# A change to a kernel

A Trainium2 kernel in raw Bass. Each change is traced through the code before it is run; then its result is given, and at the end why.

## The inputs

From the reference program:

~~~python
D_MODEL = 1024
BATCH = 1
SEQ = 1024
DEPTH = 2
GRID_W = 64
CTX_LEN = 256
N_MIXERS = 3
N_MOD = 6
EPS = 1e-6
F32 = jnp.float32
GLA_HEADS = 4
GLA_DK = D_MODEL // 2
GLA_DV = D_MODEL
GLA_HK = GLA_DK // GLA_HEADS
GLA_HV = GLA_DV // GLA_HEADS
GLA_GATE_RANK = 16
GLA_TAU = 16.0
GLA_CHUNK = 64
GLA_IN = 2 * GLA_DK + 2 * GLA_DV
MLA_HEADS = 8
MLA_NOPE = 128
MLA_ROPE = 64
MLA_QK = MLA_NOPE + MLA_ROPE
MLA_V = 128
MLA_Q_RANK = 256
MLA_KV_RANK = 128
MLA_IN = MLA_Q_RANK + MLA_KV_RANK + MLA_ROPE
MLA_QBLOCK = 128
ROPE_THETA = 10000.0
SSM_INNER = 2 * D_MODEL
SSM_HEADDIM = 64
SSM_HEADS = SSM_INNER // SSM_HEADDIM
SSM_STATE = 128
SSM_GROUPS = 4
SSM_CONV = 3
SSM_CHUNK = 64
SSM_BC = SSM_GROUPS * SSM_STATE
SSM_XBC = SSM_INNER + 2 * SSM_BC
SSM_IN = SSM_INNER + SSM_XBC + 2 * SSM_HEADS
FFN_HIDDEN = 2816
FFN_CONV = 3
N_GLA = len(range(0, DEPTH, N_MIXERS))
N_MLA = len(range(1, DEPTH, N_MIXERS))
N_SSM = len(range(2, DEPTH, N_MIXERS))
~~~

The reference program's inputs, by name, type and shape:

~~~text
x: float32 [1, 1024, 1024]
c: float32 [1, 1024]
ctx: float32 [1, 256, 1024]
c_ctx: float32 [1024]
ada_w: float32 [2, 1024, 6144]
ada_b: float32 [2, 6144]
norm_mix_w: float32 [2, 1024]
norm_ffn_w: float32 [2, 1024]
ffn_w_up: float32 [2, 1024, 5632]
ffn_conv_w: float32 [2, 3, 5632]
ffn_conv_b: float32 [2, 5632]
ffn_w_down: float32 [2, 2816, 1024]
gla_w_in: float32 [1, 1024, 3072]
gla_w_g1: float32 [1, 2, 1024, 16]
gla_w_g2: float32 [1, 2, 16, 512]
gla_b_g: float32 [1, 2, 512]
gla_norm_w: float32 [1, 256]
gla_w_out: float32 [1, 1024, 1024]
mla_w_in: float32 [1, 1024, 448]
mla_q_a_norm: float32 [1, 256]
mla_w_uq: float32 [1, 256, 1536]
mla_kv_a_norm: float32 [1, 128]
mla_w_ukv: float32 [1, 128, 2048]
mla_q_norm: float32 [1, 192]
mla_k_norm: float32 [1, 192]
mla_w_out: float32 [1, 1024, 1024]
ssm_w_in: float32 [0, 1024, 5184]
ssm_conv_w: float32 [0, 3, 3072]
ssm_conv_b: float32 [0, 3072]
ssm_dt_bias: float32 [0, 2, 32]
ssm_a_log: float32 [0, 2, 32]
ssm_d: float32 [0, 32]
ssm_norm_w: float32 [0, 2048]
ssm_w_out: float32 [0, 2048, 1024]
~~~

## The kernel

This version passes the check below. Parts that the changes do not touch are left out, as marked.

~~~python
import itertools
from contextlib import ExitStack, contextmanager
import numpy as np
import concourse.bass as bass
from concourse import mybir
F32 = mybir.dt.float32
F32R = mybir.dt.float32r
ACT = mybir.ActivationFunctionType
ALU = mybir.AluOpType
AX = mybir.AxisListType
P = 128
D = 1024
KD = D // P
CTX, SEQ = 256, 1024
T = CTX + SEQ
NT = T // P
EPS = 1e-6
BANK = 512
KB = 1024
GH, GDK, GDV = 4, 128, 256
# ... lines 21 to 27 left out
PICKS = 1 + LEVELS - COARSE + 1
# ... lines 29 to 37 left out
BOTH_SEQ = ((0, CTX, 1), (CTX, T, 0))
# ... lines 39 to 44 left out
    def __init__(self, nc, ctx):
        self.nc, self.ctx, self.n = nc, ctx, 0
        self.stage_sems = []
        self.ps = ctx.enter_context(nc.psum_tensor("ps", [P, 8, BANK], F32))
        self.psf = self.ps[:, :, :].rearrange("p b n -> p (b n)")
        self.total = self.at("squares_total", 218, [P, T])
    def at(self, name, kb, shape, dt=F32):
        self.n += 1
        return self.nc.alloc_sbuf_tensor_at(f"{name}_{self.n}", shape, dt, offset=int(kb * KB))
    def sem(self, name):
        self.n += 1
        self.stage_sems.append(self.nc.alloc_semaphore(name=f"{name}_{self.n}"))
        return self.stage_sems[-1]
# ... lines 58 to 64 left out
    def sems(self, *names):
        return [self.sem(n) for n in names]
# ... lines 67 to 69 left out
    def __init__(self, c, adaw_d):
        self.c, self.adaw_d = c, adaw_d
        c.mod = c.at("mod", 17, [P, 96, 2])
        c.normw = c.at("normw", 17.75, [P, 4, KD])
        c.ones = c.at("ones", 18, [P, P])
        c.ident = c.at("ident", 18.5, [P, P])
        c.eps = c.at("eps", 19, [P, 1])
        c.q_scale = c.at("q_scale", 20.5, [P, 2 * GH])
        self.cond = c.at("cond", 91, [P, 2, D])
        self.bias = c.at("adab", 99, [P, 96])
# ... lines 80 to 84 left out
        raw = c.at("adaw_first", 101, [P, self.FIRST, D])
        junk = c.at("adaw_product", 211, [P, 2, D])
        column = c.at("cond_column", 219, [P, KD, 2])
        bias_in, cond_in, column_in, consts_in, cond_set, column_set, multiplied, mod_set, eps_set = c.sems(
            "adab_in", "cond_in", "column_in", "consts_in", "cond_set", "column_set", "mod_multiplied", "mod_set",
            "eps_set")
        x_in = [c.sem(f"x_in{k}") for k in range(KD)]
        w_in = [c.sem(f"adaw_in{n}") for n in range(self.FIRST)]
        on_pe = len(self.ON_PE)
        sums = c.psf[:, 4 * BANK:4 * BANK + 2 * on_pe].rearrange("p (n j) -> p n j", j=2)
        @block.sync
        def _(sp):
            sp.dma_start(self.cond[:, :, :], cond_d.broadcast_to([P, 2, D])).then_inc(cond_in, 16)
            sp.dma_start(column[:, :, :], column_d).then_inc(column_in, 16)
            sp.dma_start(self.bias[:, :], adab_d).then_inc(bias_in, 16)
            for n in range(self.FIRST):
                source = turned_d[self.ON_PE.index(n)] if n in self.ON_PE else self.adaw_d[n]
                sp.dma_start(raw[:, n, :], source).then_inc(w_in[n], 16)
        @block.scalar
        def _(act):
            for k in range(KD):
                act.dma_start(x[:, k, :], x_d[:, k, :]).then_inc(x_in[k], 16)
                if k == 0:
                    for dst, src in ((c.ones[:, :], ones_d[0]), (c.normw[:, :, :], normw_d),
                                     (c.ident[:, :], ones_d[1])):
                        act.dma_start(dst, src).then_inc(consts_in, 16)
            act.wait_ge(cond_in, 16)
            act.activation(self.cond[:, :, :], self.cond[:, :, :], ACT.Silu).then_inc(cond_set, 1)
            act.wait_ge(column_in, 16)
            act.activation(column[:, :, :], column[:, :, :], ACT.Silu).then_inc(column_set, 1)
# ... lines 115 to 149 left out
    def later(self, block, blocks, conds, slots, kb, junk, tiles, opened=None):
        c = self.c
        raw = c.at("adaw_ring", kb, [P, slots, D])
        w_in = [c.sem(f"adaw_ring{s}") for s in range(slots)]
        mod_set = c.sem("mod_set")
        ends = list(itertools.accumulate(len(conds(n)) for n in blocks))
        def load(sp, tile):
            if tile == 0 and opened is not None:
                sp.wait_ge(*opened)
            for i in range(tile * len(blocks) // tiles, (tile + 1) * len(blocks) // tiles):
                if i >= slots:
                    sp.wait_ge(mod_set, ends[i - slots])
                sp.dma_start(raw[:, i % slots, :], self.adaw_d[blocks[i]]).then_inc(w_in[i % slots], 16)
        @block.vector
        def _(dve):
            done = 0
            for i, n in enumerate(blocks):
                dve.wait_ge(w_in[i % slots], 16 * (i // slots + 1))
                for j in conds(n):
                    if done:
                        dve.wait_ge(mod_set, done)
                    self.dot(dve, raw[:, i % slots, :], n, j, junk).then_inc(mod_set, 1)
                    done += 1
        return load, (mod_set, ends[-1])
def normalise(c, block, layer, which, x, h_hi, h_lo, kb, first, seqs, total=None, x_in=None, consts_in=None,
# ... lines 175 to 181 left out
        total = c.at("total", kb + 20, [P, T])
    rstd = c.at("rstd", kb + 25, [P, T])
    gain = c.at("gain", 20.75, [P, KD, 2])
    gain_set, squared, added, summed, logged, rstd_set, scaled, hi_set, low_first, lo_set = c.sems(
        "gain_set", "squared", "added", "summed", "logged", "rstd_set", "scaled", "hi_set", "low_first",
        "lo_set")
# ... lines 188 to 192 left out
    def root(a, b):
        return rstd[:, a:b] if b <= CTX else latent_rstd[:, a - CTX:b - CTX]
# ... lines 195 to 221 left out
    def _(dve):
# ... lines 223 to 234 left out
        def scale(k):
            if k >= 3:
                dve.wait_ge(lo_set, k - 2)
                if ns > 1:
                    dve.wait_ge(low_first, k - 2)
            for a, b, j in seqs:
                dve.scalar_tensor_tensor(wide[:, k % 3, a:b], x[:, k, a:b], gain[:, k, j:j + 1], root(a, b),
                                         ALU.mult, ALU.mult).then_inc(scaled, 1)
# ... lines 243 to 245 left out
        for k in range(KD):
            if k + 1 < KD:
                scale(k + 1)
            for q, (a, b, j) in enumerate(seqs):
                dve.wait_ge(hi_set, ns * k + q + 1)
                low = dve.scalar_tensor_tensor(h_lo[:, k, a:b], wide[:, k % 3, a:b], c.mod[:, base + k, j:j + 1],
# ... lines 252 to 254 left out
    def _(pe):
        if x_in is not None:
            pe.wait_ge(consts_in, 48)
            for k in range(KD):
                pe.wait_ge(squared, k + 1)
# ... lines 260 to 265 left out
        if summing:
            pe.wait_ge(added, KD)
        for t, m in groups:
            mm = pe.matmul(c.psf[:, pad + t - first:pad + t - first + m], c.ones[:, :], total[:, t:t + m],
                           start=True, stop=True)
        mm.then_inc(summed, 1)
    return lo_set
def weight_tiles(c, kb, kt):
    return (c.at("w_raw", kb, [P, 2, kt, P]), c.at("w_hi", kb + kt, [P, 2, kt, P], F32R),
            c.at("w_lo", kb + 2 * kt, [P, 2, kt, P], F32R))
def place_weights(c, block, w_d, kb, kt, freed):
    raw, w_hi, w_lo = weight_tiles(c, kb, kt)
    w_in, hi_set, split = c.sems("placed_in", "placed_hi_set", "placed_split")
    @block.sync
    def _(sp):
        sp.wait_ge(*freed)
        sp.dma_start(raw[:, :, :, :], w_d[0:2].rearrange("s p k n -> p s k n")).then_inc(w_in, 16)
    @block.gpsimd
    def _(pool):
        pool.wait_ge(w_in, 16)
        for s in range(2):
            pool.tensor_scalar(w_hi[:, s, :, :], raw[:, s, :, :], 1.0, 1.0, ALU.mult, ALU.mult
                               ).then_inc(hi_set, 1)
            pool.wait_ge(hi_set, s + 1)
            pool.tensor_tensor(w_lo[:, s, :, :], raw[:, s, :, :], w_hi[:, s, :, :].bitcast(F32),
# ... lines 291 to 297 stand in the diff
        "w_hi_set", "w_split", "tile_done", "tile_read", "squared", "squares_added")
    copied = [c.sem(f"copied{s}") for s in range(2)]
    spilled = c.sem("spilled")
    span = slice(groups[0][0], T)
    w_in = [c.sem(f"w_in{s}") for s in range(2)]
    n, pad = sum(m for _, m in groups), lead(groups)
    @block.sync
    def _(sp):
        if load_more is not None:
            for m in range(tiles):
                sp.wait_ge(split, m + 1)
                sp.dma_start(raw[:, m % 2, :, :], w_d[m]).then_inc(w_in[m % 2], 16)
                if m:
# ... lines 311 to 317 stand in the diff
        if beside is not None and on == "scalar":
            sp.dma_start(*beside).then_inc(copied[0], 16)
            sp.wait_ge(copied[0], 16)
# ... lines 321 to 326 stand in the diff
                pool.wait_ge(done, i * 2 + s + 1)
                pool.nop(nofuse=True)
                pool.tensor_scalar(w_hi[:, s, :, :], raw[:, s, :, :], 1.0, 1.0, ALU.mult,
                                   ALU.mult).then_inc(hi_set, 1)
                pool.wait_ge(hi_set, i * 2 + (s + 1 - 2 * have))
                pool.tensor_tensor(w_lo[:, s, :, :], raw[:, s, :, :],
                                   w_hi[:, s, :, :].bitcast(F32), ALU.subtract).then_inc(split, 1)
    @block.tensor
    def _(pe):
        pe.sem_inc(done, 2)
# ... lines 337 to 350 left out
        if tokens is not None:
            turn, finished, value = tokens
# ... lines 353 to 436 left out
    raw = c.at("wg1", kb, [P, KD, 64])
    w_hi = c.at("wg1_hi", kb + 2, [P, KD, 64], F32R)
    w_lo = c.at("wg1_lo", kb + 4, [P, KD, 64], F32R)
    w_in, hi_set, split = c.sems("wg1_in", "wg1_hi_set", "wg1_split")
    @block.scalar
    def _(act):
        act.dma_start(raw[:, :, :], wg1_d).then_inc(w_in, 16)
    @block.gpsimd
    def _(pool):
        pool.wait_ge(w_in, 16)
        pool.tensor_scalar(w_hi[:, :, :], raw[:, :, :], 1.0, 1.0, ALU.mult, ALU.mult).then_inc(hi_set, 1)
        pool.wait_ge(hi_set, 1)
        pool.tensor_tensor(w_lo[:, :, :], raw[:, :, :], w_hi[:, :, :].bitcast(F32),
                           ALU.subtract).then_inc(split, 1)
    return w_hi, w_lo, split
def gla_low_rank(c, block, weights, h_hi, h_lo, g1, psum_read):
    w_hi, w_lo, split = weights
    pad = lead(ALL)
    done, ones_set, read = c.sems("g1_done", "g1_ones", "g1_read")
    @block.gpsimd
    def _(pool):
        pool.memset(g1[:, :], 1.0).then_inc(ones_set, 1)
    @block.tensor
    def _(pe):
        pe.wait_ge(split, 1)
        pe.wait_ge(*psum_read)
        for t, m in ALL:
            for k in range(KD):
                for a, b in split_passes(w_hi, w_lo, h_hi, h_lo):
                    mm = pe.matmul(c.psf[0:64, pad + t:pad + t + m], a[:, k, :], b[:, k, t:t + m],
                                   start=(k == 0 and a is w_hi and b is h_hi),
                                   stop=(k == KD - 1 and a is w_lo))
        mm.then_inc(done, 1)
    @block.scalar
    def _(act):
        act.wait_ge(done, 1)
        act.wait_ge(ones_set, 1)
        for q in (0, 32):
            act.activation(g1[q:q + RANK, :], c.psf[q:q + RANK, pad:pad + T], ACT.Copy).then_inc(read, 1)
def first_value_weights(c, block, wvr_d, w_read, ring_read):
    W = 256
    raw = c.at("wvr_raw", 61, [P, 2, KD, W])
    w_hi = c.at("wvr_hi", 181, [P, 2, KD, W], F32R)
    w_lo = c.at("wvr_lo", 197, [P, 2, KD, W], F32R)
    w_in, hi_set, split = c.sems("wvr0_in", "wvr0_hi_set", "wvr0_split")
    @block.sync
    def _(sp):
        sp.wait_ge(*w_read)
        sp.dma_start(raw[:, 0, :, :], wvr_d[0]).then_inc(w_in, 16)
    @block.gpsimd
    def _(pool):
        pool.wait_ge(w_in, 16)
        pool.wait_ge(*ring_read)
        pool.tensor_scalar(w_hi[:, 0, :, :], raw[:, 0, :, :], 1.0, 1.0, ALU.mult, ALU.mult).then_inc(hi_set, 1)
        pool.wait_ge(hi_set, 1)
        pool.tensor_tensor(w_lo[:, 0, :, :], raw[:, 0, :, :], w_hi[:, 0, :, :].bitcast(F32),
                           ALU.subtract).then_inc(split, 1)
    return raw, w_hi, w_lo
class ScanGates:
    def __init__(self, c):
        W = GH * GDK
        self.tree_raw = c.at("tree_raw", 71, [P, 2 * NBLK * P])
        self.tree = c.at("tree", 61, [P, 2, NBLK * P], F32R)
        self.lg_hi = c.at("lg_hi", 181, [P, 2, W], F32R)
        self.lg_lo = c.at("lg_lo", 185, [P, 2, W], F32R)
        self.x = c.at("gate", 197, [P, W])
        self.lg = c.at("lg", 199, [P, W])
        self.w2 = c.at("w2", 201, [64, W])
        self.g1s = c.at("g1_chunk", 19.25, [64, P])
def gla_values(c, wvr_d, vr_d, h_hi, h_lo, modulate, weights, gates, g1, w2_d, tree_d):
    nc, W, RING = c.nc, 256, 5
    tiles = 2 * D // W
    raw, w_hi, w_lo = weights
    out = c.at("vr_out", 218, [P, RING, W])
    hi_set, split, done, read, small, tree_set = c.sems("wvr_hi_set", "wvr_split", "vr_done", "vr_read", "w2_in",
                                                        "tree_set")
    w_in = [c.sem(f"wvr_in{s}") for s in range(2)]
    stored = [c.sem(f"vr_stored{q}") for q in range(RING)]
    g1_copied, gate_done, gate_read, neg_set, exp_set, log_set, lg_set, lgh_set, lg_split = c.sems(
        "g1_copied", "gate_done", "gate_read", "neg_set", "exp_set", "log_set", "lg_set", "lgh_set", "lg_split")
# ... lines 517 to 521 left out
    with c.stage() as block:
        load_more, modulated = modulate.later(block, range(48, 96), lambda n: (0, 1) if n < 64 else (0,), 3, 77,
                                              c.psf[:, 6 * BANK:8 * BANK], tiles)
# ... lines 525 to 585 left out
        def _(act):
# ... lines 587 to 628 left out
            for q in range(RING):
                act.wait_ge(stored[q], (2 * NT // RING * (tiles // 2) + 1) * 16)
        @block.vector
        def _(dve):
            for d in range(2):
# ... lines 634 to 638 left out
                dve.wait_ge(log_set, d + 1)
                dve.scalar_tensor_tensor(gates.lg[:, :], gates.x[:, :], 0.0, gates.lg[:, :], ALU.min,
                                         ALU.subtract).then_inc(lg_set, 1)
# ... lines 642 to 648 stand in the diff
    state = c.at("state", 157, [P, U, GDV])
    e = c.at("decay", 165, [P, 2, NBLK * P])
    w2 = c.at("w2", 175, [64, GH * GDK])
    decayed_log = c.at("gate_log", 177, [P, GH * GDK])
    att = c.at("att", 205, [P, 2, 2, P])
    kt = c.at("k_turned", 179, [P, 2, P])
# ... lines 655 to 660 stand in the diff
        "w2_in", "mask_in", "v_first", "v_rest", "g1_copied", "gate_done", "abs_set", "exp_set", "log_set", "lg_set",
        "lgh_set", "lg_split", "e_done", "e_set", "q_set", "fade_set", "k_set", "tree_done", "turned", "kt_set",
        "cleared", "picked", "o_done", "o_added", "ks_done", "s_set")
    E_PS, TREE_PS, DIAG_PS, O_PS, KS_PS, GATE_PS = 0, 2 * BANK, 4 * BANK, 5 * BANK, 6 * BANK, 7 * BANK
    TURN_PS = DIAG_PS + P
# ... lines 666 to 668 left out
    def ends(s):
        return isinstance(s, int) and s == NT - 1
    def steps(eng, body, unrolled=False):
# ... lines 672 to 686 left out
    with c.stage() as block:
        @block.sync
        def _(sp):
            sp.dma_start(mask[:, :, :], mask_d).then_inc(mask_in, 16)
# ... lines 691 to 696 stand in the diff
                for u in range(U):
                    d, h = divmod(u, GH)
                    pool.wait_ge(e_set, s * U + (u + 1))
                    pool.wait_ge(turned, s * U + (u + 1))
                    for lo, hi in zip(PARTS, PARTS[1:]):
                        pool.tensor_tensor(
# ... lines 703 to 705 left out
                            ALU.mult).then_inc(k_set, 1)
            steps(pool, body)
        @block.tensor
        def _(pe):
# ... lines 710 to 728 left out
            def products(s, u, chunk):
                d, h = divmod(u, GH)
                raw = slice(h, h + 1), slice(GH + h, GH + h + 1)
                query, key = (qk[:, at, bass.ds(chunk[d] * P, P)][:, 0, :] for at in raw)
# ... lines 733 to 804 left out
        def _(act):
# ... lines 806 to 827 left out
            def gate_log(s, d):
                act.wait_ge(abs_set, s * 2 + (d + 1))
                act.activation(decayed_log[:, :], decayed_log[:, :], ACT.Exp, scale=-1.0).then_inc(exp_set, 1)
                act.wait_ge(exp_set, s * 2 + (d + 1))
                act.activation(decayed_log[:, :], decayed_log[:, :], ACT.Ln, bias=1.0).then_inc(log_set, 1)
            def gate_high(s, d):
                act.wait_ge(lg_set, s * 2 + (d + 1))
                if not begins(s):
                    act.wait_ge(e_done, s * U + (d * GH - GH))
                act.activation(lg_hi[:, d, :], gate_ps, ACT.Copy).then_inc(lgh_set, 1)
            def decay(s, u):
                act.wait_ge(e_done, s * U + (u + 1))
                if not begins(s) or u >= 2:
                    act.wait_ge(q_set, s * U + (u - 1))
                    act.wait_ge(fade_set, s * U + (u - 1))
# ... lines 843 to 848 stand in the diff
            act.sem_inc(log_set, 2)
            act.sem_inc(lgh_set, 2)
            decay(0, 0)
# ... lines 852 to 866 stand in the diff
                        keep_output(s + (-1), U - 1, prev)
                    if nxt and u in (1, 5):
                        gate_input(s + 1, u // 4, nxt)
                    if nxt and u in (2, 6):
                        gate_size(s + 1, u // 4)
                    if nxt and u in (3, 7):
                        gate_log(s + 1, u // 4)
                    if nxt and u == 4:
# ... lines 875 to 880 stand in the diff
            dve.sem_inc(o_added, 1)
            dve.sem_inc(lg_set, 2)
            dve.sem_inc(lg_split, 2)
# ... lines 884 to 894 left out
            def query(s, u, chunk):
                d, h = divmod(u, GH)
                dve.wait_ge(e_set, s * U + (u + 1))
                if u >= 4 or not begins(s):
                    dve.wait_ge(o_done, s * U + (u - 1))
                dve.tensor_tensor(
                    qd[:, u % 4, :].rearrange("p (b t) -> p b t", t=P),
                    e[:, u % 2, CUM * P:NQUERY * P].rearrange("p (b t) -> p b t", t=P),
                    qk[:, h, bass.ds(chunk[d] * P, P)].unsqueeze(1).broadcast_to([P, NQUERY, P]), ALU.mult
                ).then_inc(q_set, 1)
# ... lines 905 to 918 left out
            def update(s, u, chunk, fresh):
                d, h = divmod(u, GH)
                if not fresh:
                    oc = o[:, bass.ds(chunk[d], 1), h * GDV:(h + 1) * GDV]
                    dve.wait_ge(o_done, s * U + (u + 3))
                    dve.wait_ge(o_added, s * U + 1)
                    dve.tensor_tensor(oc, c.psf[:, O_PS:O_PS + GDV].unsqueeze(1), oc, ALU.add
                                      ).then_inc(o_added, 1)
                dve.wait_ge(ks_done, s * U + (u + 3))
                dve.wait_ge(s_set, s * U + U)
                dve.wait_ge(fade_set, s * U + (u + 1))
                dve.scalar_tensor_tensor(state[:, u, :], state[:, u, :], fade[:, u % 4:u % 4 + 1],
                                         c.psf[:, KS_PS:KS_PS + GDV], ALU.mult, ALU.add
                                         ).then_inc(s_set, 1)
# ... lines 933 to 945 stand in the diff
                        update(s + (-1), U - 1, prev, prev_fresh)
                    if nxt and u in (3, 7):
                        gate_sum(s + 1, u // 4)
                    if nxt and u == 4:
                        gate_low(s + 1, 0)
                    if prev and u == 0:
# ... lines 952 to 1046 stand in the diff
PRODUCTS = (0, 1, 2, 4, 3, 5, 6)
DOWN = (1, 6, 5, 0, 2, 3, 4)
TO = (("11",), ("21",), ("21", "22"), ("11",), ("21",), ("22",), ("12",))
ONTO = (4, 5, 6)
# ... lines 1051 to 1058 left out
def block_ffn(c, block, layer, resid, first, seqs, wup_d, conv_d, wdn_d, blocks_d, spill_d, out_d, squares):
# ... lines 1060 to 1068 left out
    low = c.at("x_low", 141, [P, KD, T], F32R)
# ... lines 1070 to 1078 left out
    raw = c.at("up_raw", 181, [P, 2, KD, P])
    s1, s2, s4 = (c.at(f"w_sum{q}", kb, [P, HK, P]) for q, kb in ((1, 189), (2, 191), (4, 215)))
    w_hi = [c.at(f"w_hi{q}", 193 + 4 * q, [P, HK, P], F32R) for q in range(RING)]
    w_lo = [c.at(f"w_lo{q}", 195 + 4 * q, [P, HK, P], F32R) for q in range(RING)]
    y = c.at("conv", 205, [P, 2, n])
    sq = c.at("resid_sq", 205, [P, HK, W])
# ... lines 1085 to 1095 left out
    (small, gain_set, summed, logged, rstd_set, scaled, scaled1, shifted, differed, x_hi_set, x_split) = c.sems(
        "small", "gain_set", "summed", "logged", "rstd_set", "scaled", "scaled1", "shifted", "differed",
        "x_hi_set", "x_split")
# ... lines 1099 to 1117 left out
        at = V0 if half else G0
        return c.psf[:, at:at + n]
    late = u(1)
# ... lines 1121 to 1128 left out
    def units(eng, body, end=FT):
# ... lines 1130 to 1135 left out
    def down_steps(eng, q, body, head, after=None):
# ... lines 1137 to 1195 left out
        def load(q, k, ring):
            sp.dma_start(d_raw[ring][:, :], blocks_d[DOWN[q], k]).then_inc(d_in[ring], 16)
# ... lines 1198 to 1336 left out
        for at, m in pieces(V0, n):
# ... lines 1338 to 1435 left out
        def high(pos, k, source, bias):
            name = PRODUCTS[pos]
            if bias is None:
                act.activation(x_hi[name][:, k, :], source[:, k, :], ACT.Copy).then_inc(x_hi_set, 1)
            else:
                act.activation(x_hi[name][:, k, :], source[:, k, :], ACT.Identity, bias=bias
                               ).then_inc(x_hi_set, 1)
# ... lines 1443 to 1518 left out
        ready = (None, None, s3_set, None, s2_set, s1_set, s4_set)
# ... lines 1520 to 1597 left out
        def scale(k, half):
            at, end = first + half * W, first + half * W + W
            for a, b, j in seqs:
                a, b = max(a, at), min(b, end)
                if a < b:
                    dve.scalar_tensor_tensor(resid[:, k, a:b], resid[:, k, a:b], gain[:, k, j:j + 1],
                                             late[:, a - first:b - first], ALU.mult, ALU.mult
                                             ).then_inc(scaled1 if half else scaled, 1)
# ... lines 1606 to 1784 left out
        def _(sp):
            for dst, src in pairs:
                sp.dma_start(dst, src).then_inc(done, 16)
            sp.wait_ge(done, 16 * len(pairs))
def gla_layer(c, a, x0):
    h_hi = c.at("h0_hi", 101, [P, KD, T], F32R)
    h_lo = c.at("h0_lo", 141, [P, KD, T], F32R)
    qk = c.at("qk", 21, [P, 2 * GH, T])
    g1 = c.at("g1", 213, [64, T])
    def keep(act, m, ps):
        return act.activation(qk[:, bass.ds(m, 1), :], ps.unsqueeze(1), ACT.Copy,
                              scale=c.q_scale[:, bass.ds(m, 1)])
    modulate = Modulation(c, a["adaw"])
    with c.stage() as block:
# ... lines 1799 to 1801 left out
        ready = normalise(c, block, 0, 0, x0, h_hi, h_lo, 181, 0, BOTH_SEQ, None, x_in, consts_in, eps_set, multiply)
        load_more, modulated = modulate.later(block, range(16, 48), lambda n: (0, 1), 4, 181,
                                              c.psf[:, 6 * BANK:8 * BANK], 2 * GH, (ready, KD))
        psum_read, split = project(c, block, a["wqk"], 2 * GH, KD, h_hi, h_lo, ALL, 61, keep, ready=ready,
                                   load_more=load_more)
        gla_low_rank(c, block, low_rank, h_hi, h_lo, g1, psum_read)
        weights = first_value_weights(c, block, a["wvr"], split, modulated)
    gates = ScanGates(c)
# ... lines 1810 to 1826 stand in the diff
    def evacuate(dve, m, ps):
        for a, b, j in seqs:
            r = resid[:, bass.ds(m, 1), a:b]
            last = dve.scalar_tensor_tensor(
                r, ps[:, a - first:b - first].unsqueeze(1),
                c.mod[:, bass.ds(m + (layer * 48 + 2 * KD), 1), j:j + 1], r, ALU.mult, ALU.add)
            if b < T:
# ... lines 1834 to 1840 stand in the diff
                  a[f"blocks{layer}"], a[f"spill{layer}"], out_d, squares=out_d is None)
KEYS = ((0, 512), (512, 512), (1024, 256))
def mla_constants(c, block, a):
    qa, kva = c.at("qa", 213, [P, 2]), c.at("kva", 213.25, [P, 1])
    fold, half = c.at("fold", 212, [P, P]), c.at("half", 212.5, [P, P])
    norms, rope = c.at("qk_norms", 20, [P, 4]), c.at("rope", 206, [P, T])
    consts_in = c.sem("consts_in")
    @block.sync
    def _(sp):
        pairs = ((qa[:, :], a["qa"]), (kva[:, :], a["kva"]), (norms[:, 0:2], a["qn"]), (norms[:, 2:4], a["kn"]),
                 (half[:, :], a["eye"][2]), (fold[:, :], a["eye"][3]), (rope[:, :], a["rope"]))
        for dst, src in pairs:
            sp.dma_start(dst, src).then_inc(consts_in, 16)
        sp.wait_ge(consts_in, 16 * len(pairs))
    return qa, kva, norms, half, fold, rope
def mla_latents(c, block, raw, cq_hi, cq_lo, ckv, ckv_hi, ckv_lo, k_pe, pe_sq, consts):
    nc = c.nc
    sq = c.at("sq", 21, [P, 4, T])
    total = c.at("total", 41, [P, 2, T])
    rstd = c.at("rstd", 51, [P, 2, T])
    full = c.at("full", 61, [P, 2, T])
    turn = c.at("turn", 71, [P, T])
    qa, kva, norms, half, fold, rope = consts
    squared, summed, logged, rstd_set, full_set, hi_set, lo_set, rotated, folded, copied = c.sems(
# ... lines 1865 to 1869 left out
    def _(act):
        for j in range(4):
            act.activation(sq[:, j, :], raw[:, j, :], ACT.Square).then_inc(squared, 1)
        for n, (at, width) in enumerate(((A, Q_RANK), (B, P))):
            act.wait_ge(summed, n + 1)
            act.activation(total[:, n, :], c.psf[:, at:at + T], ACT.Ln, scale=1.0 / width,
                           bias=c.eps[:, :]).then_inc(logged, 1)
# ... lines 1877 to 1925 left out
PREPARE = {0: (("w", 0),), 5: (("k", 0),), 6: (("k", 1),), 7: (("k", 2),), 8: (("k_sum", 0),),
# ... lines 1927 to 1934 left out
def attention(c, block, a, cq_hi, cq_lo, ckv, ckv_hi, ckv_lo, k_pe, pe_sq, rope, norms, o2, latents):
# ... lines 1936 to 1952 left out
    sq = c.at("k_sq", 176, [P, T])
# ... lines 1954 to 1962 left out
    MAX, NEG, SUM, INV, LOG, QR = range(6)
# ... lines 1964 to 1971 left out
    (s_done, max_set, neg_set, p_set, inv_set, normed, turned, pth_set, ptl_set, pv_done, o_set) = c.sems(
        "s_done", "max_set", "neg_set", "p_set", "inv_set", "normed", "turned", "pth_set", "ptl_set",
        "pv_done", "o_set")
# ... lines 1975 to 1986 left out
    squared = [piece for steps in PREPARE.values() for piece in steps if piece[0] in ("q", "q_pe")]
# ... lines 1988 to 2000 left out
        def load(h, slot):
            sp.dma_start(wk[:, :], a["wukv"][h, :, 0:P]).then_inc(wk_in, 16)
            sp.dma_start(wq[:, :, :], a["wuq"][h]).then_inc(wq_in, 16)
            if begins(h):
                sp.wait_ge(*rope_read)
            else:
                sp.wait_ge(piece_done, (h - 1) * NP + number("v", 0) + 1)
            sp.dma_start(wv[:, slot, :], a["wukv"][h, :, P:2 * P]).then_inc(wv_in, 16)
# ... lines 2009 to 2388 left out
    raw = c.at("latents", 101, [P, 4, T])
# ... lines 2390 to 2392 left out
        ready = normalise(c, block, 1, 0, resid, h_hi, h_lo, 101, 0, BOTH_SEQ, c.total)
# ... lines 2394 to 2408 left out
        placed = place_weights(c, block, a["wmo"], 181, KD, pieces)
    y_hi = c.at("y1_hi", 53, [P, KD, T], F32R)
    y_lo = c.at("y1_lo", 93, [P, KD, T], F32R)
    with c.stage() as block:
        ready = split_outputs(c, block, o2, y_hi, y_lo)
# ... lines 2414 to 2416 left out
    hi_set, lo_set = c.sems("y_hi_set", "y_lo_set")
    @block.scalar
    def _(act):
        for k in range(MH):
            act.activation(y_hi[:, k, CTX:T], o2[:, k, :], ACT.Copy).then_inc(hi_set, 1)
    @block.vector
    def _(dve):
        for k in range(MH):
            dve.wait_ge(hi_set, k + 1)
            dve.tensor_tensor(y_lo[:, k, CTX:T], o2[:, k, :], y_hi[:, k, CTX:T].bitcast(F32), ALU.subtract
                              ).then_inc(lo_set, 1)
# ... lines 2428 to 2432 left out
        resid = gla_layer(c, a, x0)
# ... lines 2434 to 2439 left out
    mask = np.zeros((2, P, PICKS, P), np.float32)
# ... lines 2441 to 2443 left out
        low, high = np.minimum(t, edge), np.maximum(t, edge)
# ... lines 2445 to 2453 left out
    mask[1] = mask[0][::-1, :, ::-1]
# ... lines 2455 to 2459 left out
    at = np.arange(SEQ)
# ... lines 2461 to 2476 left out
def lay_out(i):
    i = {k: np.asarray(v) for k, v in i.items()}
    tokens = np.concatenate([i["ctx"][0], i["x"][0]])
# ... lines 2480 to 2490 left out
    half = np.zeros((P, P), np.float32)
# ... lines 2492 to 2498 left out
    g1 = np.zeros((D, 64), np.float32)
    w2 = np.zeros((64, dk), np.float32)
    for d in range(2):
        g1[:, 32 * d:32 * d + RANK] = i["gla_w_g1"][0, d]
        w2[32 * d:32 * d + RANK] = i["gla_w_g2"][0, d]
        w2[32 * d + RANK] = i["gla_b_g"][0, d]
# ... lines 2505 to 2511 stand in the diff
        a[f"up{n}"] = tiles_of(up, P)
        taps = np.concatenate([i["ffn_conv_w"][n], i["ffn_conv_b"][n][None]])
        a[f"conv{n}"] = np.ascontiguousarray(
# ... lines 2515 to 2531 left out
def kernel(**inputs):
# ... lines 2533 to 2536 left out
    drams = {k: nc.dram_tensor(f"in_{k}", v.shape, F32, kind="ExternalInput").ap()
             for k, v in arrays.items()}
    drams["vr"] = nc.dram_tensor("vr", (NT, P, 2 * D), F32).ap()
    drams["spill"] = nc.dram_tensor("spill", (P, KD, SEQ), F32).ap()
    drams["spill0"] = nc.dram_tensor("spill0", (P, KD, T), F32).ap()
    drams["blocks0"] = nc.dram_tensor("blocks0", (7, PAIRS, P, T // 2), F32).ap()
    drams["spill1"] = nc.dram_tensor("spill1", (P, KD, SEQ), F32).ap()
    drams["blocks1"] = nc.dram_tensor("blocks1", (7, PAIRS, P, SEQ // 2), F32).ap()
# ... lines 2545 to 2549 left out
~~~

## The check

Each version is built for the chip and then run in the instruction-level simulator with its race detector on. The run must end, and the outputs must be finite and agree with the reference within bounds. A version can fail by a data race, a semaphore race, a deadlock, NaN or inf, wrong values, a read of memory that it has not written, or a refusal by the build. The simulator fills memory that was never written with NaN and refuses most reads of bytes that still belong to an earlier tile.

## Change 1, to the kernel above

~~~diff
--- before.py
+++ after.py
@@ -291,7 +291,7 @@
                                ALU.subtract).then_inc(split, 1)
     return raw, w_hi, w_lo
 def project(c, block, w_d, tiles, kt, x_hi, x_lo, groups, kb, evacuate, on="scalar", beside=None,
-            squares=None, ready=None, tokens=None, load_more=None, placed=None, spill=None):
+            squares=None, ready=None, tokens=None, load_more=None, placed=None, spill=None, loaded=False):
     raw, w_hi, w_lo = placed or weight_tiles(c, kb, kt)
     have = 0 if placed is None else 1
     hi_set, split, done, read, squared, summed = c.sems(
@@ -311,7 +311,7 @@
                     load_more(sp, m - 1)
             load_more(sp, tiles - 1)
             return
-        with sp.Fori(have, tiles // 2, 1) as i:
+        with sp.Fori(1 if loaded else have, tiles // 2, 1) as i:
             for s in range(2):
                 sp.wait_ge(split, i * 2 + s + 1)
                 sp.dma_start(raw[:, s, :, :], w_d[i * 2 + s]).then_inc(w_in[s], 16)
@@ -321,6 +321,9 @@
     @block.gpsimd
     def _(pool):
         pool.sem_inc(split, 2 + 2 * have)
+        if loaded:
+            for s in range(2):
+                pool.sem_inc(w_in[s], 16)
         with pool.Fori(have, tiles // 2, 1) as i:
             for s in range(2):
                 pool.wait_ge(w_in[s], (i + (1 - have)) * 16)
@@ -642,7 +645,7 @@
                 dve.wait_ge(lgh_set, d + 1)
                 dve.tensor_tensor(gates.lg_lo[:, d, :], gates.lg[:, :], gates.lg_hi[:, d, :].bitcast(F32),
                                   ALU.subtract).then_inc(lg_split, 1)
-def gla_scan(c, qk, v, o, g1, gates, mask_d, w2_d, vr_d):
+def gla_scan(c, qk, v, o, g1, gates, mask_d, w2_d, vr_d, norm, wgo_d):
     nc, U = c.nc, 2 * GH
     tree, g1s, lg_hi, lg_lo = gates.tree, gates.g1s, gates.lg_hi, gates.lg_lo
     mask = c.at("mask", 151, [P, 2, PICKS * P])
@@ -655,6 +658,10 @@
     qd = c.at("q_decayed", 189, [P, 4, NQUERY * P])
     kd = [c.at("k_decayed0", 208, [P, NKEY * P]), c.at("k_decayed1", 218, [P, NKEY * P])]
     fade = c.at("fade", 19.75, [P, 4])
+    junk = c.at("o_squares", 203, [P, 2, GDV])
+    wgo = c.at("wgo_first", 181, [P, 2, KD, P])
+    squared, logged, rs_set, wgo_in, r_in, column_in = c.sems(
+        "o_squared", "o_logged", "o_rs_set", "wgo_in", "r_in", "gnorm_in")
     (w2_in, mask_in, v_first, v_rest, g1_copied, gate_done, abs_set, exp_set, log_set, lg_set, lgh_set, lg_split,
      e_done, e_set, q_set, fade_set, k_set, tree_done, turned, kt_set, cleared, picked, o_done, o_added,
      ks_done, s_set) = c.sems(
@@ -691,6 +698,14 @@
             for at, sem in ((slice(0, 2), v_first), (slice(2, NT), v_rest)):
                 sp.dma_start(v[:, at, :], vr_d[at, :, 0:D].rearrange("t p n -> p t n")).then_inc(sem, 16)
             sp.dma_start(w2[:, :], w2_d).then_inc(w2_in, 16)
+            sp.dma_start(norm.column[:, :], norm.column_d).then_inc(column_in, 16)
+            sp.wait_ge(g1_copied, 2 * NT)
+            sp.dma_start(norm.r[0][:, :], vr_d[0, :, D:2 * D]).then_inc(r_in, 16)
+            sp.wait_ge(e_done, NT * U)
+            sp.dma_start(wgo[:, :, :, :], wgo_d[0:2].rearrange("s p k n -> p s k n")).then_inc(wgo_in, 16)
+            sp.wait_ge(column_in, 16)
+            sp.wait_ge(r_in, 16)
+            sp.wait_ge(wgo_in, 16)
         @block.gpsimd
         def _(pool):
             def body(pool, s, chunk, nxt, prev, fresh, prev_fresh):
@@ -843,6 +858,19 @@
                     act.wait_ge(k_set, s * (U * KPARTS) + (u - 1) * KPARTS)
                 act.activation(e[:, u % 2, :], c.psf[:, E_PS:E_PS + NBLK * P], ACT.Exp,
                                scale=1.0 / TAU).then_inc(e_set, 1)
+            def square(s, n, tile):
+                before = 0 if isinstance(s, int) and s == 2 else (s - 6) * (2 * GH)
+                if n >= 2 or not isinstance(before, int) or before:
+                    act.wait_ge(squared, before + (n - 1))
+                h = n % GH
+                act.activation(junk[:, n % 2, :].unsqueeze(1), o[:, bass.ds(tile, 1), h * GDV:(h + 1) * GDV],
+                               ACT.Square, accum_out=norm.ms[:, bass.ds(tile, 1), h]).then_inc(squared, 1)
+            def root(tiles, squares, n):
+                act.wait_ge(squared, squares)
+                act.activation(norm.rs[:, tiles, :], norm.ms[:, tiles, :], ACT.Ln, scale=1.0 / GDV,
+                               bias=c.eps[:, :]).then_inc(logged, 1)
+                act.wait_ge(logged, n)
+                act.activation(norm.rs[:, tiles, :], norm.rs[:, tiles, :], ACT.Exp, scale=-0.5).then_inc(rs_set, 1)
             act.sem_inc(g1_copied, 2)
             act.sem_inc(abs_set, 2)
             act.sem_inc(exp_set, 2)
@@ -852,15 +880,15 @@
             decay(0, 1)
             def body(act, s, chunk, nxt, prev, fresh, prev_fresh):
                 for u in range(U):
-                    act.wait_ge(turned, s * U + (u + 3))
-                    act.wait_ge(ks_done, s * U + (u + 1))
-                    act.activation(kt[:, u % 2, :], c.psf[:, TURN_PS:TURN_PS + P], ACT.Copy
-                                   ).then_inc(kt_set, 1)
                     fading(s, u)
                     if u + 2 < U:
                         decay(s, u + 2)
                     elif nxt:
                         decay(s + 1, u + 2 - U)
+                    act.wait_ge(turned, s * U + (u + 3))
+                    act.wait_ge(ks_done, s * U + (u + 1))
+                    act.activation(kt[:, u % 2, :], c.psf[:, TURN_PS:TURN_PS + P], ACT.Copy
+                                   ).then_inc(kt_set, 1)
                     if u and fresh:
                         keep_output(s, u - 1, chunk)
                     elif not u and prev_fresh:
@@ -875,6 +903,15 @@
                         gate_high(s + 1, 0)
                     if prev and u == 0:
                         gate_high(s, 1)
+                    if prev and not prev_fresh and 1 <= u <= GH:
+                        if u == 1:
+                            act.wait_ge(o_added, s * U + 1)
+                        for n in (2 * u - 2, 2 * u - 1):
+                            square(s, n, prev[n // GH])
+                    if isinstance(s, int) and s == 2 and u == GH + 1:
+                        root(slice(0, 2), 2 * GH, 1)
+                    if ends(s) and u == GH + 1:
+                        root(slice(3, NT - 1), 8 * GH, 2)
             steps(act, body)
         @block.vector
         def _(dve):
@@ -933,13 +970,14 @@
             dve.wait_ge(mask_in, 16)
             dve.wait_ge(cleared, 1)
             query(0, 0, (0, 1))
+            query(0, 1, (0, 1))
             def body(dve, s, chunk, nxt, prev, fresh, prev_fresh):
                 for u in range(U):
                     attention(s, u)
-                    if u + 1 < U:
-                        query(s, u + 1, chunk)
+                    if u + 2 < U:
+                        query(s, u + 2, chunk)
                     elif nxt:
-                        query(s + 1, 0, nxt)
+                        query(s + 1, u + 2 - U, nxt)
                     if u:
                         update(s, u - 1, chunk, fresh)
                     elif prev:
@@ -952,95 +990,79 @@
                         gate_low(s, 1)
             steps(dve, body, unrolled=True)
             update(NT - 1, U - 1, (NT - 1, 2), False)
-def gla_finish(c, block, o, y_hi, y_lo, gnorm_d, vr_d):
-    nc = c.nc
-    gnorm = c.at("gnorm", 101, [P, GDV])
-    ms = c.at("mean_square", 102, [P, 2, GH])
-    rs = c.at("o_rstd", 102.25, [P, 2, GH])
-    junk = c.at("squares", 103, [P, GH, GDV])
-    r = c.at("r", 151, [P, 2, D])
+class OutputNorm:
+    def __init__(self, c, column_d):
+        self.ms = c.at("mean_square", 20, [P, NT, GH])
+        self.rs = c.at("o_rstd", 20.25, [P, NT, GH])
+        self.column, self.column_d = c.at("gnorm_column", 19.875, [P, 2]), column_d
+        self.r = [c.at("r0", 213, [P, D]), c.at("r1", 151, [P, D]), c.at("r2", 155, [P, D])]
+def gla_finish(c, block, o, y_hi, y_lo, norm, vr_d):
+    junk = c.at("squares", 101, [P, 2 * GH, GDV])
     y = c.at("y", 159, [P, 2, D])
-    small, squared, logged, rs_set, normed, gated, turned, hi_set, lo_set = c.sems(
-        "small", "squared", "logged", "rs_set", "normed", "gated", "y_turned", "y_hi_set", "y_lo_set")
-    r_in = [c.sem(f"r_in{s}") for s in range(2)]
-    def tiles(eng, ahead, behind):
-        ahead(0, 0)
-        with eng.Fori(0, NT // 2 - 1, 1) as i:
-            ahead(i, 1)
-            behind(i, 0)
-            ahead(i + 1, 0)
-            behind(i, 1)
-        ahead(NT // 2 - 1, 1)
-        behind(NT // 2 - 1, 0)
-        behind(NT // 2 - 1, 1)
-    @block.sync
-    def _(sp):
-        sp.dma_start(gnorm[:, :], gnorm_d.broadcast_to([P, GDV])).then_inc(small, 16)
+    late = slice(2, NT, NT - 3)
+    squared, logged, rs_set, normed, turned, hi_set, lo_set = c.sems(
+        "squared", "logged", "rs_set", "normed", "y_turned", "y_hi_set", "y_lo_set")
+    r_in = [c.sem(f"r_in{s}") for s in range(3)]
+    def turned_half(half):
+        return c.ps[:, 6 + half, :].rearrange("p (k t) -> p k t", t=P)
     @block.scalar
     def _(act):
-        act.preload_act_table_set("natural_log_exp_and_others")
-        act.sem_inc(squared, GH)
-        def sums(i, s):
-            t = i * 2 + s
-            act.wait_ge(gated, t + 1)
-            act.dma_start(r[:, s, :], vr_d[t, :, D:2 * D]).then_inc(r_in[s], 16)
+        def load(t):
+            act.dma_start(norm.r[t % 3][:, :], vr_d[t, :, D:2 * D]).then_inc(r_in[t % 3], 16)
+        load(1)
+        load(2)
+        for n, t in enumerate((2, NT - 1)):
             for h in range(GH):
-                act.wait_ge(squared, t * GH + (h + 1))
-                act.activation(junk[:, h, :].unsqueeze(1), o[:, bass.ds(t, 1), h * GDV:(h + 1) * GDV],
-                               ACT.Square, accum_out=ms[:, s, h:h + 1]).then_inc(squared, 1)
-            act.wait_ge(squared, t * GH + 2 * GH)
-            act.wait_ge(normed, t * GH + GH)
-            act.activation(rs[:, s, :], ms[:, s, :], ACT.Ln, scale=1.0 / GDV, bias=c.eps[:, :]
-                           ).then_inc(logged, 1)
-            act.wait_ge(logged, t + 1)
-            act.activation(rs[:, s, :], rs[:, s, :], ACT.Exp, scale=-0.5).then_inc(rs_set, 1)
-        def high(i, s):
-            t = i * 2 + s
+                act.activation(junk[:, n * GH + h, :], o[:, t, h * GDV:(h + 1) * GDV], ACT.Square,
+                               accum_out=norm.ms[:, t, h:h + 1]).then_inc(squared, 1)
+        act.wait_ge(squared, 2 * GH)
+        act.activation(norm.rs[:, late, :], norm.ms[:, late, :], ACT.Ln, scale=1.0 / GDV, bias=c.eps[:, :]
+                       ).then_inc(logged, 1)
+        act.wait_ge(logged, 1)
+        act.activation(norm.rs[:, late, :], norm.rs[:, late, :], ACT.Exp, scale=-0.5).then_inc(rs_set, 1)
+        for t in range(NT):
+            if t + 3 < NT:
+                act.wait_ge(normed, (t + 1) * GH)
+                load(t + 3)
             for half in range(2):
-                act.wait_ge(turned, t * 2 + (half + 5))
-                act.activation(y_hi[:, 4 * half:4 * half + 4, bass.ds(t * P, P)],
-                               c.ps[:, 6 + half, :].rearrange("p (k t) -> p k t", t=P),
-                               ACT.Copy).then_inc(hi_set, 1)
-        tiles(act, sums, high)
+                act.wait_ge(turned, t * 2 + half + 1)
+                act.activation(y_hi[:, half::2, t * P:(t + 1) * P], turned_half(half), ACT.Copy,
+                               scale=norm.column[:, half:half + 1]).then_inc(hi_set, 1)
     @block.vector
     def _(dve):
-        dve.sem_inc(gated, 2)
-        dve.sem_inc(lo_set, 2)
-        dve.sem_inc(normed, 2 * GH)
-        dve.wait_ge(small, 16)
-        def norm(i, s):
-            t = i * 2 + s
-            dve.wait_ge(turned, t * 2 + 2)
-            dve.wait_ge(rs_set, t + 1)
+        dve.sem_inc(r_in[0], 16)
+        def scale(t):
+            if t >= 2:
+                dve.wait_ge(turned, t * 2 - 2)
+            dve.wait_ge(r_in[t % 3], (t // 3 + 1) * 16)
+            if t in (2, NT - 1):
+                dve.wait_ge(rs_set, 1)
             for h in range(GH):
                 w = slice(h * GDV, (h + 1) * GDV)
-                dve.scalar_tensor_tensor(y[:, s, w].unsqueeze(1), o[:, bass.ds(t, 1), w],
-                                         rs[:, s, h:h + 1], gnorm[:, :].unsqueeze(1), ALU.mult, ALU.mult
-                                         ).then_inc(normed, 1)
-            dve.wait_ge(r_in[s], (i + 1) * 16)
-            dve.wait_ge(normed, t * GH + 3 * GH)
-            dve.tensor_tensor(y[:, s, :], y[:, s, :], r[:, s, :], ALU.mult).then_inc(gated, 1)
-        def low(i, s):
-            t = i * 2 + s
+                dve.scalar_tensor_tensor(y[:, t % 2, w], o[:, t, w], norm.rs[:, t, h:h + 1], norm.r[t % 3][:, w],
+                                         ALU.mult, ALU.mult).then_inc(normed, 1)
+        def low(t):
             for half in range(2):
-                at = slice(4 * half, 4 * half + 4)
-                dve.wait_ge(hi_set, t * 2 + (half + 1))
-                dve.tensor_tensor(y_lo[:, at, bass.ds(t * P, P)],
-                                  c.ps[:, 6 + half, :].rearrange("p (k t) -> p k t", t=P),
-                                  y_hi[:, at, bass.ds(t * P, P)].bitcast(F32), ALU.subtract
-                                  ).then_inc(lo_set, 1)
-        tiles(dve, norm, low)
+                dve.wait_ge(hi_set, t * 2 + half + 1)
+                dve.scalar_tensor_tensor(y_lo[:, half::2, t * P:(t + 1) * P], turned_half(half),
+                                         norm.column[:, half:half + 1],
+                                         y_hi[:, half::2, t * P:(t + 1) * P].bitcast(F32), ALU.mult, ALU.subtract
+                                         ).then_inc(lo_set, 1)
+        scale(0)
+        for t in range(NT):
+            if t + 1 < NT:
+                scale(t + 1)
+            low(t)
     def turn(pe, t):
-        if t == 0:
-            pe.sem_inc(turned, 4)
-        pe.wait_ge(gated, t + 3)
+        pe.wait_ge(normed, (t + 1) * GH)
         for half in range(2):
-            pe.wait_ge(lo_set, t * 2 + (half + 1))
-            for k in range(4):
-                at = (4 * half + k) * P
-                mm = pe.transpose(c.ps[:, 6 + half, k * P:(k + 1) * P], y[:, t % 2, at:at + P], c.ident[:, :])
+            if t:
+                pe.wait_ge(lo_set, t * 2 + half - 1)
+            for n in range(4):
+                at = (2 * n + half) * P
+                mm = pe.transpose(c.ps[:, 6 + half, n * P:(n + 1) * P], y[:, t % 2, at:at + P], c.ident[:, :])
             mm.then_inc(turned, 1)
-    return turn, lo_set, 2
+    return turn, lo_set, 0
 HK = KD // 2
 PAIRS = FT // 2
 RING = 3
@@ -1810,17 +1832,18 @@
     gla_values(c, a["wvr"], a["vr"], h_hi, h_lo, modulate, weights, gates, g1, a["w2"], a["tree"])
     v = c.at("v", 71, [P, NT, D])
     o = c.at("o", 111, [P, NT, D])
-    gla_scan(c, qk, v, o, g1, gates, a["mask"], a["w2"], a["vr"])
+    norm = OutputNorm(c, a["gnorm_column"])
+    gla_scan(c, qk, v, o, g1, gates, a["mask"], a["w2"], a["vr"], norm, a["wgo"])
     y_hi = c.at("y_hi", 21, [P, KD, T], F32R)
     y_lo = c.at("y_lo", 61, [P, KD, T], F32R)
     resid = c.at("resid", 141, [P, KD, T])
     with c.stage() as block:
-        tokens = gla_finish(c, block, o, y_hi, y_lo, a["gnorm"], a["vr"])
+        tokens = gla_finish(c, block, o, y_hi, y_lo, norm, a["vr"])
         add_projection(c, block, a["wgo"], y_hi, y_lo, resid, ALL, BOTH_SEQ, 0, 181, (resid[:, :, :], a["xT"]),
-                       c.total, tokens=tokens, spill=a["spill0"])
+                       c.total, tokens=tokens, spill=a["spill0"], loaded=True)
     return resid
 def add_projection(c, block, w_d, y_hi, y_lo, resid, groups, seqs, layer, kb, load, total, ready=None,
-                   tokens=None, placed=None, spill=None):
+                   tokens=None, placed=None, spill=None, loaded=False):
     first = groups[0][0]
     added = c.sem("resid_added")
     sq = c.at("resid_sq", kb + 3 * KD, [P, 2, T])
@@ -1834,7 +1857,7 @@
                 last.then_inc(added, 1)
         return last
     project(c, block, w_d, KD, KD, y_hi, y_lo, groups, kb, evacuate, on="vector", beside=load,
-            squares=(resid, sq, total), ready=ready, tokens=tokens, placed=placed, spill=spill)
+            squares=(resid, sq, total), ready=ready, tokens=tokens, placed=placed, spill=spill, loaded=loaded)
 def block_layer(c, a, layer, resid, first, seqs, out_d=None):
     with c.stage() as block:
         block_ffn(c, block, layer, resid, first, seqs, a[f"up{layer}"], a[f"conv{layer}"], a[f"dn{layer}"],
@@ -2505,7 +2528,7 @@
     a["wg1"] = tiles_of(g1, 64)[0]
     a["w2"] = w2
     a["tree"], a["mask"] = tree_constants()
-    a["gnorm"] = i["gla_norm_w"].reshape(1, GDV)
+    a["gnorm_column"] = np.ascontiguousarray(i["gla_norm_w"].reshape(2, P).T)
     a["wgo"] = tiles_of(i["gla_w_out"][0], P)
     for n in range(2):
         up = i["ffn_w_up"][n].reshape(D, 2, FT, P).transpose(0, 2, 1, 3).reshape(D, -1)
~~~

### Trace

1. The hunks in order.
- `project`: new flag `loaded`; SP loop starts at 1; POOL adds 16 to `w_in[0]`, `w_in[1]`.
- `gla_scan`: new `junk` (203 KiB, 2 KiB), `wgo` (181 KiB, 8 KiB), six semaphores.
- SP: a DMA into `norm.column`; DMAs into `norm.r[0]` (213 KiB) and `wgo`, behind `g1_copied`, `e_done`.
- ACT: `square`, `root`; the `kt` copy moves behind `fading` and `decay`; calls of `square`, `root`.
- DVE: `query` runs two ahead.
- `OutputNorm` (`ms` 20, `rs` 20.25, `column` 19.875, `r` 213/151/155); `gla_finish` rewritten, banks 6 and 7.
- `gla_layer`, `add_projection`, `lay_out`: plumbing, `gnorm_column`.

2. `project` with `loaded`, `have` = 0, 8 tiles. POOL presets `split` = 2, `w_in[s]` = 16. Trip i=0 waits `w_in[s]` ≥ 16, met by the preset; each split adds 1, giving 3 and 4. SP i=1 waits `split` ≥ 3, 4, so it overwrites `raw[:, s]` only after POOL's reads, and brings `w_in[s]` to 32, the value POOL wants at i=1. Last trip: SP waits 7, 8; POOL waits 64 = 16 + 3·16. The DMA increments follow the presets through `split`. The counts agree.

3. Is `raw` written before POOL reads it? `wgo_first` and `w_raw` are different names at 181 KiB with the same shape [P, 2, 8, P]; the DMA fills all 8 KiB, and `sp.wait_ge(wgo_in, 16)` ends it inside the scan stage. Both come from `alloc_sbuf_tensor_at` at fixed offsets. The passing code already writes `squares_total` at 218 while other names share it, but that is a write before a read under one name. Whether the simulator accepts a read under `w_raw` of bytes written under `wgo_first` is not stated by the Trainium skill; it stays an open risk, not a finding.

4. What does `wgo` overwrite? 181–189 KiB holds `lg_hi` and `lg_lo`; `qd` starts at 189. The DMA waits `e_done` ≥ 80. `decay(s, u)` waits `e_done` ≥ s·8+u+1, so 80 is the last decay product (s=9, u=7), with no preset. The PE reads of `lg_hi`/`lg_lo` are in left-out lines; the last writers `gate_high(9, 1)` and `gate_low(9, 1)` feed those products and so precede 80.

5. What does `norm.r[0]` overwrite? 213–217 KiB lies in `g1` (213–218). The DMA waits `g1_copied` ≥ 20: preset 2 plus 2 per step for s=0..8 with `nxt` gives 20, the last copy. `kd[0]` at 208 and `kd[1]` at 218: `NKEY` is left out; `kd[0]` already had to end before the live `g1` at 213. `junk` 203–205 sits between `qd` (189 + 4·NQUERY·0.5 KiB, NQUERY left out) and `att` at 205; it fits for NQUERY ≤ 7. With `tree` in 61–71 KiB, 2·NBLK·512 B ≤ 10 KiB gives NBLK ≤ 10, and `kd[0]` within 5 KiB agrees; `tree_raw` bounds nothing tighter. The exact value is not printed.

6. Small buffers. `ms`: 10·4·4 = 160 B at 20 KiB; `rs` 160 B at 20.25; `q_scale` at 20.5; `fade` 16 B at 19.75; `column` 8 B at 19.875; `g1s` 19.25–19.75. No overlap. `qk_norms` at 20 belongs to layer 1.

7. Which tiles are squared? Forward order 0,1,2..9; backward 1,0,9..2 (last step `(NT - 1, 2)`). Step 0 fresh, 1 adds, 2–5 fresh, 6–9 add. `prev and not prev_fresh` holds at s=2 (tiles 1,0), 7 (6,5), 8 (7,4), 9 (8,3). `before` = 0, 8, 16, 24; total 32 = 8·GH. `root(slice(0,2), 8, 1)` and `root(slice(3,9), 32, 2)` read only written `ms`; tiles 2 and 9 are done in `gla_finish` via `slice(2, 10, 7)`. `junk` slot n%2 reuse: wait `squared` ≥ before+n−1 covers square n−2. The form `not isinstance(before, int) or before` avoids testing a register value.

8. Is `o` final when squared? `act.wait_ge(o_added, s * U + 1)`. `update` itself waits `o_added` ≥ s·8+1 with preset 1, which means the count includes all updates of steps up to s−1, fresh steps being counted through left-out `keep_output` or presets. The same value at s=2 is 17: all of steps 0 and 1. Can it block? At ACT (s, u=1) it needs DVE `update(s−1, 7)`, issued in DVE body (s, 0) after `attention(s,0)` and `query(s,2)`. `query(s,2)` needs `e_set` ≥ s·8+3, from `decay(s,2)` at ACT (s,0), already issued. No cycle there.

9. Does `query` two ahead cycle or race? `qd` slot u%4; `query(s,u)` waits `o_done` ≥ s·8+u−1, with preset 2 (from `u + 3` in `update`), so item u−4 is complete: the slot's last reader. In DVE body u, `query(u+2)` needs `decay(u+2)`, issued at ACT u. That waits `q_set` ≥ u+1 (query u, issued at DVE u−2), `fade_set` (`fading(u)` just before), `k_set` of item u from POOL, `e_done` of item u+2 from PE. Before the change `decay(u+2)` stood behind the `kt` copy u, so moving it earlier removes a dependence. New is that `update(u−1)` now stands behind `query(u+2)`, hence behind PE's e product u+2. If PE issued that product behind a wait on `s_set` or `o_added` of item u−1 there would be a cycle; the PE order is left out. Prologue: `decay(0,0)`, `decay(0,1)` feed both opening queries. `q_set` total: 2 + 78 = 80.

10. `kt` copy: it keeps both waits, `turned` and `ks_done`. POOL waits `turned` ≥ u+1, independent of the copy u.

11. `gla_finish` ring. `r[1]` 151–155, `r[2]` 155–159, `y` 159–167, `junk` 101–109 (above `y_lo` end 101, below `o` 111). `load(t+3)` waits `normed` ≥ (t+1)·4, after `scale(t)` read that slot. `r_in[0]`: preset 16, tile 3 → 32, matching (3//3+1)·16; the preset precedes the DMA through `normed`. `scale(t)` waits `turned` ≥ 2t−2, all transposes of t−2. PE waits `lo_set` ≥ 2t+half−1, low(t−1, half), which itself waited `hi_set`, so ACT and DVE never share bank 6 or 7 at once. ACT at t needs `normed` of t, then `turned`; DVE `scale(t+1)` needs load t+1, issued at ACT t−2. No cycle. Return value 0 matches the removed preset of 2 on `lo_set`. `resid` (141–181) is loaded after SP's loop; `r[0]` 213–217 against `sq` at 205–215 is written only after tiles finish, which needs all tokens.

12. Values. Block 2n+half is head n, half `half`; partition p carries weight index half·128+p = `column[p, half]`. `y_hi[:, half::2]` matches. ACT writing F32R with a pointer scale, DVE with one PSUM input: legal. lo = ps·col − hi.

13. No certain fault appears. Open risks: the read of `w_raw` written as `wgo_first`, and the unseen PE order. The riskiest new access is the `wgo` DMA over `lg_hi`/`lg_lo`, closed by `sp.wait_ge(e_done, NT * U)`. The forecast is a pass.

Verdict before the run: it passes the check (chance of passing: 66 in 100).

### Result

The version read memory that it had not written, or went out of bounds.

~~~text
RuntimeError: Attempt to read data for sbuf tensor w_raw_207_10281 (id: 74) accessed memory that's potentially conflicting with
  - wgo_first_157_3141 (line 53, 
~~~

## Trying a fix

The message names a read through `w_raw_207_10281` that conflicts with `wgo_first_157_3141`; it is cut after "line 53,". 207 and 157 are the numbers that `at` appends. Step 3 raised this as an open risk. The scan's DMA fills 181 to 189 KiB through `wgo`. `project` then takes a second tensor there from `weight_tiles`, at `kb` 181, and with `loaded` SP starts at trip 1, so POOL's trip 0 reads through `w_raw` bytes that only `wgo_first` wrote. The new `wgo` line and the skipped trip set it off. A repair must give writer and reader one tensor: passing `wgo` on keeps the early load, which reloading would lose. `norm.r`, `norm.ms`, `norm.rs` and `norm.column` already cross the stages as shared handles.

~~~diff
--- before.py
+++ after.py
@@ -271,6 +271,6 @@
         mm.then_inc(summed, 1)
     return lo_set
-def weight_tiles(c, kb, kt):
-    return (c.at("w_raw", kb, [P, 2, kt, P]), c.at("w_hi", kb + kt, [P, 2, kt, P], F32R),
+def weight_tiles(c, kb, kt, raw=None):
+    return (c.at("w_raw", kb, [P, 2, kt, P]) if raw is None else raw, c.at("w_hi", kb + kt, [P, 2, kt, P], F32R),
             c.at("w_lo", kb + 2 * kt, [P, 2, kt, P], F32R))
 def place_weights(c, block, w_d, kb, kt, freed):
@@ -292,6 +292,6 @@
     return raw, w_hi, w_lo
 def project(c, block, w_d, tiles, kt, x_hi, x_lo, groups, kb, evacuate, on="scalar", beside=None,
-            squares=None, ready=None, tokens=None, load_more=None, placed=None, spill=None, loaded=False):
-    raw, w_hi, w_lo = placed or weight_tiles(c, kb, kt)
+            squares=None, ready=None, tokens=None, load_more=None, placed=None, spill=None, loaded=None):
+    raw, w_hi, w_lo = placed or weight_tiles(c, kb, kt, loaded)
     have = 0 if placed is None else 1
     hi_set, split, done, read, squared, summed = c.sems(
@@ -312,5 +312,5 @@
             load_more(sp, tiles - 1)
             return
-        with sp.Fori(1 if loaded else have, tiles // 2, 1) as i:
+        with sp.Fori(have if loaded is None else 1, tiles // 2, 1) as i:
             for s in range(2):
                 sp.wait_ge(split, i * 2 + s + 1)
@@ -322,5 +322,5 @@
     def _(pool):
         pool.sem_inc(split, 2 + 2 * have)
-        if loaded:
+        if loaded is not None:
             for s in range(2):
                 pool.sem_inc(w_in[s], 16)
@@ -660,5 +660,5 @@
     fade = c.at("fade", 19.75, [P, 4])
     junk = c.at("o_squares", 203, [P, 2, GDV])
-    wgo = c.at("wgo_first", 181, [P, 2, KD, P])
+    wgo = norm.wgo = c.at("wgo_first", 181, [P, 2, KD, P])
     squared, logged, rs_set, wgo_in, r_in, column_in = c.sems(
         "o_squared", "o_logged", "o_rs_set", "wgo_in", "r_in", "gnorm_in")
@@ -1841,8 +1841,8 @@
         tokens = gla_finish(c, block, o, y_hi, y_lo, norm, a["vr"])
         add_projection(c, block, a["wgo"], y_hi, y_lo, resid, ALL, BOTH_SEQ, 0, 181, (resid[:, :, :], a["xT"]),
-                       c.total, tokens=tokens, spill=a["spill0"], loaded=True)
+                       c.total, tokens=tokens, spill=a["spill0"], loaded=norm.wgo)
     return resid
 def add_projection(c, block, w_d, y_hi, y_lo, resid, groups, seqs, layer, kb, load, total, ready=None,
-                   tokens=None, placed=None, spill=None, loaded=False):
+                   tokens=None, placed=None, spill=None, loaded=None):
     first = groups[0][0]
     added = c.sem("resid_added")
~~~

POOL's first splits now read the very tensor that the scan's DMA filled, and SP's later loads write it too, so no second name owns 181 to 189 KiB. Shape, offset and every semaphore count stay as they were, and no space is added. What remains is a fault hidden behind this one: the rewritten `gla_finish` and the rest of the projection had not run to their end. The traced counts there agree, so a pass is likely. Chance of passing: 82 in 100.

The patched version passed the check.

The run confirms that one shared tensor satisfies the check; nothing ran on a chip. Addresses, waits and DMAs stay the same, so the patch only quiets the check and gives up no early load. The cause's "bytes that only `wgo_first` wrote" is false: `lg_hi` and `lg_lo` occupied 181 to 189 KiB earlier, and `wgo_first` wrote there last. For the same reason "no second name owns 181 to 189 KiB" holds only between the preload and the projection's read. No other place to mend shows in the printed code.

## Why change 1 failed

The deciding rule stands in the check's description: most reads of bytes that still belong to an earlier tile are refused. Before the change SP's trip 0 wrote both halves of `raw` through the tensor that POOL then read. Only the checker objects: offset, shape and dtype match, and `sp.wait_ge(wgo_in, 16)` ends the DMA in the scan stage, the same ordering as in the patched version (chip not run).

The trace in hindsight. Step 3 found the two names and left the read as "an open risk, not a finding", although the check's description states the refusal. The printed code also showed how earlier preloads were protected: `place_weights` and `first_value_weights` split `raw` where they load it and return `w_hi` and `w_lo`, so that writer and reader share one tensor. `loaded=True` passes only a flag. Step 13 then ranked the DMA over `lg_hi`/`lg_lo` as riskiest; the patched version keeps that DMA.

Step 11 says `resid` "is loaded after SP's loop". That printed line is guarded by `on == "scalar"`, and `add_projection` passes `on="vector"`, so the claim was unsupported.

To carry over. When a change moves a load into an earlier stage and skips it in the consumer, check that the consumer reads through the very tensor that was written. A second `c.at` at the same offset and shape is another tile to the simulator, and most reads through it are refused while the bytes still belong to the first, that is, until they are written through the second.
